# A change to a kernel

A Trainium2 kernel in Tile for eight cores. Each change is traced through the code before it is run; then its result is given, and at the end why.

## The inputs

From the reference program:

~~~python
D_MODEL = 1024
BATCH = 1
SEQ = 256
DEPTH = 1
CHUNK = 64
D_A = D_MODEL
CONV_A_WIDTH = 31
D_B = D_MODEL
CONV_B_WIDTH = 3
D_C = D_MODEL
POOL_WINDOWS = (2, 4, 8, 16)
N_POOL_GROUPS = len(POOL_WINDOWS)
GROUP_C = D_C // N_POOL_GROUPS
N_BRANCHES = 3
IN_COLS = 2 * D_A + 3 * D_B + D_C + N_BRANCHES * D_MODEL
N_EXPERTS = 16
N_EXPERT_GROUPS = 4
EXPERTS_PER_GROUP = N_EXPERTS // N_EXPERT_GROUPS
TOP_K = 2
D_EXPERT = D_MODEL // 2
LN_EPS = 1e-5
DEEPNORM_ALPHA = (2 * DEPTH) ** 0.25
DEEPNORM_BETA = (8 * DEPTH) ** -0.25
kernel_name = "hybrid_conv_pool_gated_moe_trunk"
_drawn_inputs = setup_float32
def setup_float32(seed: int = 0) -> dict:
    key = jax.random.key(0)
    ks = jax.random.split(key, 24)
    f32 = jnp.float32
    def nrm(k, shape, scale):
        return jax.random.normal(k, shape, f32) * scale
    L = DEPTH
    return {
        "x": nrm(ks[0], (BATCH, SEQ, D_MODEL), 1.0),
        "w_in": nrm(ks[1], (L, D_MODEL, IN_COLS), D_MODEL ** -0.5),
        "b_in": nrm(ks[2], (L, IN_COLS), 0.01),
        "conv_a_w": nrm(ks[3], (L, CONV_A_WIDTH, D_A), CONV_A_WIDTH ** -0.5),
        "conv_a_b": nrm(ks[4], (L, D_A), 0.01),
        "ln_a_g": 1.0 + nrm(ks[5], (L, D_A), 0.01),
        "ln_a_b": nrm(ks[6], (L, D_A), 0.01),
        "w_a_out": nrm(ks[7], (L, D_A, D_MODEL), D_A ** -0.5 * DEEPNORM_BETA),
        "conv_b_w": nrm(ks[8], (L, CONV_B_WIDTH, D_B), CONV_B_WIDTH ** -0.5),
        "w_b_out": nrm(ks[9], (L, D_B, D_MODEL), D_B ** -0.5 * DEEPNORM_BETA),
        "w_c_group": nrm(ks[10], (L, N_POOL_GROUPS, GROUP_C, GROUP_C), GROUP_C ** -0.5 * DEEPNORM_BETA),
        "c_scale": 1.0 + nrm(ks[11], (L, D_C), 0.01),
        "w_o": nrm(ks[12], (L, D_MODEL, D_MODEL), D_MODEL ** -0.5 * DEEPNORM_BETA),
        "b_o": nrm(ks[13], (L, D_MODEL), 0.01),
        "ln1_g": 1.0 + nrm(ks[14], (L, D_MODEL), 0.01),
        "ln1_b": nrm(ks[15], (L, D_MODEL), 0.01),
        "w_router": nrm(ks[16], (D_MODEL, N_EXPERTS), D_MODEL ** -0.5),
        "b_router": nrm(ks[17], (N_EXPERTS,), 0.01),
        "w_exp_gate": nrm(ks[18], (L, N_EXPERTS, D_MODEL, D_EXPERT), D_MODEL ** -0.5),
        "w_exp_up": nrm(ks[19], (L, N_EXPERTS, D_MODEL, D_EXPERT), D_MODEL ** -0.5),
        "w_exp_down": nrm(ks[20], (L, N_EXPERTS, D_EXPERT, D_MODEL), D_EXPERT ** -0.5 * DEEPNORM_BETA),
        "ln2_g": 1.0 + nrm(ks[21], (L, D_MODEL), 0.01),
        "ln2_b": nrm(ks[22], (L, D_MODEL), 0.01),
    }
def setup_float32(seed=0):
    import zlib
    import numpy as np
    out = dict(_drawn_inputs(seed))
    spreads = {}
    factors = {'b_in': 4.28,
     'conv_a_b': 4.279,
     'ln_a_g': 8.0,
     'ln_a_b': 8.0,
     'c_scale': 8.0,
     'b_o': 3.445,
     'ln1_g': 3.01,
     'ln2_g': 5.504,
     'ln2_b': 5.652}
    for name, (base, spread) in spreads.items():
        noise = np.random.default_rng([zlib.crc32(name.encode()), seed]).standard_normal(out[name].shape)
        drawn = base * np.exp(spread * noise) if base else spread * noise
        out[name] = __import__('jax').numpy.asarray(drawn.astype(out[name].dtype))
    for name, factor in factors.items():
        out[name] = (out[name] * factor).astype(out[name].dtype)
    return out
def setup_inputs():
    return {k: jnp.asarray(v).astype(jnp.bfloat16) for k, v in setup_float32(0).items()}
~~~

## The kernel

This version passes the check below. Parts that the changes do not touch are left out, as marked.

~~~python
import numpy as np
import ml_dtypes
import concourse.bass as bass
from concourse import mybir
DT = mybir.dt
BF, F16, F32, I32 = DT.bfloat16, DT.float16, DT.float32, DT.int32
ALU = mybir.AluOpType
ACT = mybir.ActivationFunctionType
AX = mybir.AxisListType
ALL = ("core_a", "core_b", "hbm")
GROUPS = [list(range(8))]
ALPHA = 2.0 ** 0.25
EPS = 1e-5
CAP = 64
FAR = 1000.0
def input_shard_spec():
    return {
        "conv_a_w": (None, None, ALL),
        "conv_a_b": (None, ALL),
        "ln_a_g": (None, ALL),
        "ln_a_b": (None, ALL),
        "w_a_out": (None, None, ALL),
# ... lines 23 to 32 left out
def _pool_tables():
    t = np.arange(256)
    mats = np.zeros((4, 128, 2, 256), np.float32)
    inv = np.zeros((4, 256), np.float32)
    for g, w in enumerate((2, 4, 8, 16)):
        cnt = np.minimum(t + 1, w)
        m = ((t[:, None] <= t[None, :]) & (t[:, None] > t[None, :] - w)).astype(np.float32)
        m -= np.diag(cnt.astype(np.float32))
        mats[g] = m.reshape(2, 128, 256).transpose(1, 0, 2)
        inv[g] = 1.0 / cnt
    return mats, inv
def kernel(tc, ins, outs):
    nc = tc.nc
    V, S, P, T = nc.vector, nc.scalar, nc.gpsimd, nc.tensor
    out = outs[0]
    pid = nc.partition_id()
    grp = pid // 2
    def after(inst, dep, why):
        tc.add_manual_dep(inst.ins, dep.ins.name,
                          mybir.DependencyInfo(mybir.DependencyClass.Sync, mybir.DependencyReason.DATA), reason=why)
    mats, inv = _pool_tables()
    mats_d = nc.inline_tensor(mats.astype(ml_dtypes.bfloat16).reshape(4 * 128, 512), name="poolmat")
    inv_d = nc.inline_tensor(inv, name="poolinv")
    eye = np.eye(128, dtype=np.float32)
    idx = np.arange(128)
    jj, bp = idx // 32, idx % 32
    same = (bp[:, None] == bp[None, :]).astype(np.float32) / 4.0
    sel = (np.arange(4)[:, None] == jj[None, :]).astype(np.float32)
    tri = (idx[:, None] < idx[None, :]).astype(np.float32) - FAR * eye
    idb_d = nc.inline_tensor(eye.astype(ml_dtypes.bfloat16), name="identb")
    own = np.stack([(idx[:, None] % 16 + 16 * b == np.arange(32)[None, :]) for b in range(2)], 1).astype(np.float32).reshape(128, 64)
    c16 = np.concatenate([eye, np.broadcast_to(np.arange(CAP, dtype=np.float32) - FAR, (128, CAP)),
                          eye * ALPHA], 1)
    c16_lo = (eye * ALPHA - (eye * ALPHA).astype(np.float16).astype(np.float32))
    c16_d = nc.inline_tensor(np.concatenate([c16, c16_lo, tri, np.ones((128, 128), np.float32), own], 1).astype(np.float16), name="c16")
    cf_d = nc.inline_tensor(same, name="cf32")
    sel_d = nc.inline_tensor(sel.astype(ml_dtypes.bfloat16), name="selln2")
    ENG = mybir.EngineType
    with tc.sbuf_pool(name="w", bufs=1) as W, tc.sbuf_pool(name="act", bufs=1) as A, \
            tc.tile_pool(name="ps", bufs=1, space=bass.MemoryType.PSUM) as PS:
        NST = 12 + 32
        sta_in = A.tile([128, 12], F32, name="sta_in")
        sta = A.tile([128, 8, 12], F32, name="sta")
        aT_in = A.tile([128, 256], F16, name="aT_in")
        aT = A.tile([128, 8, 256], F16, name="aT")
        yb_in = A.tile([128, 256], BF, name="yb_in")
        ybT = A.tile([128, 8, 256], BF, name="ybT")
        mg_in = A.tile([128, 256], F16, name="mg_in")
        mgT = A.tile([128, 8, 256], F16, name="mgT")
        st1_in = A.tile([128, NST], F32, name="st1_in")
        st1 = A.tile([128, 8, NST], F32, name="st1")
        x1_in = A.tile([128, 2, 128], F16, name="x1_in")
        x1 = A.tile([128, 2, 8, 128], F16, name="x1")
        y_in = A.tile([128, 4, 2, 256], F16, name="y_in")
        yr = [A.tile([128, 1024], F16, name=f"yr{h}") for h in range(2)]
        o_in = A.tile([128, 256], BF, name="o_in")
        og = A.tile([128, 8, 256], BF, name="og")
        slots = [(sta, sta), (aT, aT), (ybT, ybT), (mgT, mgT), (st1, st1), (x1, x1),
                 ("y0", 0), ("y1", 0), ("o0", og), ("o1", og)]
        shared = [sta, aT, ybT, mgT, st1, x1, yr[0], yr[1], og]
        with tc.collective(replica_groups=GROUPS, shared_outs=[t[:] for t in shared], sems=len(slots)) as cc, \
                tc.manual_schedule(engines={ENG.PE, ENG.Activation, ENG.DVE, ENG.SP, ENG.Pool}):
            sem = {}
            for (k, _), sm_ in zip(slots, cc.sems):
                sem[k if isinstance(k, str) else id(k)] = sm_
            def gather(dst, src, pat="R p f -> S p R f", sizes=None):
                s_ = sem[id(dst)]
                inc = cc.remote_dma_broadcast_einops(dst[:], src[:], remote_sem=s_, repeat=pat, sizes=sizes)
                return lambda: cc.wait_inc(s_, inc, acquire=[dst[:]])
            def gatherT(dst, src):
                return gather(dst, src, "R (p o) f -> S (R p) o f", {"o": 8})
            xs = ins["x"][0]
            x_sb = A.tile([128, 2, 1024], BF, name="x_sb")
# ... lines 106 to 108 left out
            ident = W.tile([128, 128], BF, name="ident")
            S.dma_start(out=ident[:], in_=idb_d[:, :])
            rows = W.tile([40, 128], BF, name="rows")
# ... lines 112 to 114 left out
            brow = W.tile([1, 4, 128], BF, name="brow")
            S.dma_start(out=brow[:, 0, :], in_=ins["conv_a_b"][:, :])
            rows2 = W.tile([8, 128], BF, name="rows2")
# ... lines 118 to 125 left out
            def load_win(name, col0, ncols, off):
                t = W.tile([128, 8, ncols], BF, name="w_" + name, tag="tag_" + name)
                d = nc.sync.dma_start(out=t[:], in_=w_in[:, bass.ds(col0 + off, ncols)].rearrange("(o p) c -> p o c", p=128))
                wt[name] = t
                return d
            load_win("ag", 1024, 128, pid * 128)
            load_win("av", 0, 128, pid * 128)
            load_win("xb", 4096, 128, pid * 128)
            load_win("cc", 3072, 128, pid * 128)
            load_win("bb", 2048, 128, pid * 128)
            load_win("c", 5120, 256, grp * 256)
            load_win("g0", 6144, 128, pid * 128)
            c16_sb = W.tile([128, 768], F16, name="c16_sb")
            P.dma_start(out=c16_sb[:], in_=c16_d[:, :])
            P.dma_start(out=brow[:, 1, :], in_=ins["b_o"][:, :])
            for i, nm in enumerate(("ln1_g", "ln1_b")):
                P.dma_start(out=brow[:, 2 + i, :], in_=ins[nm][:, bass.ds(pid * 128, 128)])
            wro = W.tile([128, 16], BF, name="wro")
            P.dma_start(out=wro[:], in_=ins["w_router"][bass.ds(pid * 128, 128), :])
            ident16, iota = c16_sb[:, 0:128], c16_sb[:, 128:128 + CAP]
            tri_sb, ones16 = c16_sb[:, 448:576], c16_sb[:, 576:704]
            xres = A.tile([128, 2, 128], BF, name="xres")
            P.tensor_copy(xres[:], x_sb[:, :, bass.ds(pid * 128, 128)])
            ones_row = W.tile([1, 128], BF, name="ones_row")
            V.memset(ones_row[:], 1.0)
            warm = W.tile([128, 512], BF, name="warm")
            V.memset(warm[:], 0.0)
            mhalf = W.tile([128, 2], F32, name="mhalf")
            V.memset(mhalf[:], -0.5)
            onesf = W.tile([128, 128], F32, name="onesf")
            V.memset(onesf[:], 1.0)
            epsc = W.tile([128, 1], F32, name="epsc")
            V.memset(epsc[:], EPS)
            apad = A.tile([128, 288], F16, name="apad")
            V.memset(apad[:, 0:32], 0.0)
            u = A.tile([128, 260], F32, name="u")
            V.memset(u[:, 0:2], 0.0)
            dsc = W.tile([128, 8], F32, name="dsc")
            S.activation(dsc[:, 0:2], mhalf[:], ACT.Sigmoid)
            def trt(shape, dt, nm):
                return PS.tile(shape, dt, name=nm, tag="tr", bufs=2)
            def pjt(shape, nm):
                return PS.tile(shape, F32, name=nm, tag="pj", bufs=3)
            def smt(shape, nm, dt=F32):
                return PS.tile(shape, dt, name=nm, tag="sm")
            def warmup(n, dep=None):
                wps = PS.tile([128, 512], F32, name="wps", tag="conv1")
                for i in range(n):
                    m = T.matmul(wps[:], lhsT=warm[:, 0:128], rhs=warm[:], start=True, stop=True)
                    if i == 0 and dep is not None:
                        after(m, dep, "warm")
            warmup(8)
            xT = A.tile([128, 8, 256], BF, name="xT")
# ... lines 179 to 184 left out
            vec = W.tile([128, 48], F32, name="vec")
            vec2 = W.tile([128, 8], F32, name="vec2")
# ... lines 187 to 189 left out
            def col(i):
                return vec[:, i:i + 1] if i < 40 else vec2[:, i - 40:i - 39]
            diag = [W.tile([128, 128], BF, name=f"diag{k}") for k in range(31)]
            def build(k0, k1):
                for k in range(k0, k1):
                    if k % 3 == 2:
                        S.mul(diag[k][:], ident[:], col(RW_A + k))
                    else:
                        V.tensor_scalar(diag[k][:], ident[:], col(RW_A + k), None, op0=ALU.mult)
            build(0, 9)
            def proj(name):
                ps = pjt([128, 256], "ps_" + name)
                for o in range(8):
                    T.matmul(ps[:], lhsT=wt[name][:, o, :], rhs=xT[:, o, :], start=(o == 0), stop=(o == 7))
                return ps
            ps = proj("ag")
            sg = A.tile([128, 256], F32, name="sg")
# ... lines 207 to 212 left out
            pc = [PS.tile([128, 128], F32, name=f"pc{b}", tag=("conv0", "tr")[b], bufs=1 + b) for b in range(2)]
            for b in range(2):
                for k in range(31):
                    T.matmul(pc[b][:], lhsT=apad[:, b * 128 + k:b * 128 + k + 128], rhs=diag[k][:],
                             start=(k == 0), stop=False)
                T.matmul(pc[b][:], lhsT=ones_row[:], rhs=brow[:, 0, :], start=False, stop=True)
                bn = V.bn_stats(sta_in[:, 6 * b:6 * b + 6], pc[b][:])
            gather(sta, sta_in)()
            d = load_win("g1", 7168, 128, pid * 128)
            after(d, bn, "pace")
            load_win("g2", 8192, 128, pid * 128)
            pm = W.tile([128, 2, 256], BF, name="pm")
            nc.sync.dma_start(out=pm[:], in_=mats_d[bass.ds(grp * 128, 128), :].rearrange("p (b t) -> p b t", b=2))
            wc = W.tile([128, 2, 128], BF, name="wc")
            nc.sync.dma_start(out=wc[:], in_=ins["w_c_group"][0, 0].rearrange("(o p) c -> p o c", p=128))
            invr = W.tile([1, 256], F32, name="invr")
            nc.sync.dma_start(out=invr[:], in_=inv_d[bass.ds(grp, 1), :])
            wr = W.tile([128, 8, 16], BF, name="wr")
            g1k = W.tile([128, 2, 8], BF, name="g1k")
            brr = W.tile([1, 16], BF, name="brr")
            same_t = W.tile([128, 128], F32, name="same_t")
            sel_sb = W.tile([4, 128], BF, name="sel_sb")
            lnr = W.tile([4, 2, 256], BF, name="lnr")
            nc.sync.dma_start(out=wr[:], in_=ins["w_router"].rearrange("(p k) e -> p k e", k=8))
            for i, nm in enumerate(("ln1_g", "ln1_b")):
                nc.sync.dma_start(out=g1k[:, i, :], in_=ins[nm].rearrange("o (p k) -> (o p) k", k=8))
            nc.sync.dma_start(out=brr[:], in_=ins["b_router"][None, :])
            def late_loads():
                nc.sync.dma_start(out=same_t[:], in_=cf_d[:, :])
                nc.sync.dma_start(out=sel_sb[:], in_=sel_d[:, :])
                for i, nm in enumerate(("ln2_g", "ln2_b")):
                    nc.sync.dma_start(out=lnr[:, i, :], in_=ins[nm].rearrange("o (j c) -> (o j) c", j=4))
            def load_out(nm):
                t = W.tile([128, 8, 128], BF, name="o_" + nm)
                d = nc.sync.dma_start(out=t[:], in_=ins[nm][0].rearrange("(p o) c -> p o c", o=8))
                return t, d
# ... lines 249 to 251 left out
            xb = A.tile([128, 256], F32, name="xb")
# ... lines 253 to 259 left out
            def ln_coeffs(src, nm):
                mv = A.tile([128, 2, 2], F32, name=f"mv{nm}")
                agg = []
                for b in range(2):
                    agg.append(V.bn_aggr(mv[:, b, :], src[:, :, 6 * b:6 * b + 6]))
                rs = A.tile([128, 2], F32, name=f"rs{nm}")
                V.tensor_scalar(rs[:], mv[:, :, 1], EPS, None, op0=ALU.add)
                P.tensor_tensor(rs[:], rs[:], mhalf[:], op=ALU.pow)
                return mv, rs, agg[0]
            mva, rsa, _ = ln_coeffs(sta, "a")
            gbw = W.tile([128, 16], F32, name="gbw")
            P.tensor_scalar(gbw[:], wro[:], col(R_G1), None, op0=ALU.mult)
            g16 = W.tile([128, 2, 16], F16, name="g16")
# ... lines 273 to 275 left out
            xh = A.tile([128, 2, 128], F16, name="xh")
# ... lines 277 to 280 left out
            sz = A.tile([128, 256], F32, name="sz")
            z = A.tile([128, 256], F32, name="z")
# ... lines 283 to 285 left out
            cv = A.tile([128, 256], F32, name="cv")
# ... lines 287 to 289 left out
            cu = A.tile([128, 2, 256], F16, name="cu")
# ... lines 291 to 297 left out
            V.scalar_tensor_tensor(cv[:], u[:, 2:258], col(RW_B + 2), cv[:], op0=ALU.mult, op1=ALU.add)
            ybo = V.scalar_tensor_tensor(yb_in[:], psbb[:], col(R_BI + 2), cv[:], op0=ALU.add, op1=ALU.mult)
            w_yb = gatherT(ybT, yb_in)
            gk = W.tile([128, 2, 8, 16], F32, name="gk")
            for i in range(2):
                P.tensor_tensor(gk[:, i], wr[:], g1k[:, i, :].unsqueeze(2).broadcast_to([128, 8, 16]), op=ALU.mult)
            sow = A.tile([128, 2, 2, 32], F16, name="sow")
            P.memset(sow[:], 0.0)
            for hl in range(2):
                for b in range(2):
                    P.tensor_copy(sow[:, hl, b, 16 * b:16 * b + 16], c16_sb[:, bass.ds(192 + hl * 128 + pid * 16, 16)])
            yov = A.tile([128, 4, 2, 256], F16, name="yov")
            P.memset(yov[:], 0.0)
            gkr = W.tile([128, 32], F32, name="gkr")
            w_aT()
            w_yb()
            wo, d = load_out("w_o")
            after(d, ybo, "pace")
            late_loads()
            gts = []
            def gate(i):
                ps = proj(f"g{i}")
                g_ = A.tile([128, 256], F32, name=f"gt{i}")
                S.activation(g_[:], ps[:], ACT.Sigmoid, bias=col(R_BI + 6 + i))
                gts.append(g_)
            gate(0)
            V.tensor_reduce(gkr[:].rearrange("p (a e) -> p a e", a=2), gk[:].rearrange("p a k e -> p a e k"), AX.X, ALU.add)
            invb_p = smt([128, 256], "invb_p")
            T.matmul(invb_p[:], lhsT=onesf[0:1, :], rhs=invr[:], start=True, stop=True)
            invb = W.tile([128, 256], F32, name="invb")
            S.copy(invb[:], invb_p[:])
            gate(1)
            gate(2)
            pl = A.tile([128, 2, 256], F16, name="pl")
            for h in range(2):
                ps = pjt([128, 256], "ps_pl")
                for b in range(2):
                    T.matmul(ps[:], lhsT=cu[:, b, h * 128:(h + 1) * 128], rhs=pm[:, b, :],
                             start=(b == 0), stop=(b == 1))
                V.tensor_tensor(pl[:, h, :], ps[:], invb[:], op=ALU.mult)
# ... lines 338 to 344 left out
            ta = A.tile([128, 256], F32, name="ta")
            V.tensor_tensor(ta[:], psa[:], gts[0][:], op=ALU.mult)
            acc = A.tile([128, 256], F32, name="acc")
# ... lines 348 to 352 left out
            tb = A.tile([128, 256], F32, name="tb")
# ... lines 354 to 359 left out
            woT = W.tile([128, 8, 128], BF, name="woT")
# ... lines 361 to 366 left out
            lnb = W.tile([128, 2, 256], F32, name="lnb")
# ... lines 368 to 370 left out
            gb1 = W.tile([128, 2, 128], F32, name="gb1")
# ... lines 372 to 374 left out
            pwr = PS.tile([128, 8, 32], F32, name="pwr", tag="conv0")
            for o in range(8):
                T.matmul(pwr[:, o, :], lhsT=woT[:, o, :], rhs=g16[:].rearrange("p a e -> p (a e)"), start=True, stop=True)
            wrs = W.tile([128, 8, 16], F32, name="wrs")
            wrl = W.tile([128, 8, 16], F32, name="wrl")
            wrx = W.tile([128, 8, 32], BF, name="wrx")
# ... lines 381 to 388 left out
            boc = A.tile([128, 1], F32, name="boc")
            V.tensor_copy(boc[:], pxr[:, 2, 0:1])
            xrT = A.tile([128, 256], F32, name="xrT")
            V.tensor_scalar(xrT[:], pxr[:, 0:2, :].rearrange("p b t -> p (b t)"), ALPHA, boc[:], op0=ALU.mult, op1=ALU.add)
            S.copy(gb1[:], pgb[:])
            gw = A.tile([128, 2, 16], F32, name="gw")
            bwb = A.tile([128, 16], F32, name="bwb")
            V.tensor_copy(gw[:].rearrange("p a e -> p (a e)"), pgw[:])
            V.tensor_tensor(bwb[:], gw[:, 1, :], pbr[:], op=ALU.add)
            S.copy(lnb[:], pln[:])
            warmup(7)
            h1 = A.tile([128, 2, 128], F32, name="h1")
            lrl = A.tile([128, 2, 16], F32, name="lrl")
            lrv = st1_in[:, 12:44].rearrange("p (b e) -> p b e", b=2)
            pmr = smt([128, 2, 16], "pmr")
            for b in range(2):
                pmx = PS.tile([128, 128], F32, name=f"pmx{b}", tag=f"conv{b}")
                T.matmul(pmx[:], lhsT=ones_row[:], rhs=brow[:, 1, :], start=True, stop=False)
                for o in range(8):
                    T.matmul(pmx[:], lhsT=mgT[:, o, b * 128:(b + 1) * 128], rhs=wo[:, o, :],
                             start=False, stop=(o == 7))
                if b == 1:
                    for c in range(2):
                        T.matmul(pmr[:, c, :], lhsT=xrT[:, c * 128:(c + 1) * 128], rhs=gbw[:], start=True, stop=False)
                        for o in range(8):
                            for q in range(2):
                                T.matmul(pmr[:, c, :], lhsT=mgT[:, o, c * 128:(c + 1) * 128], rhs=wrx[:, o, 16 * q:16 * q + 16],
                                         start=False, stop=(o == 7 and q == 1))
                V.scalar_tensor_tensor(h1[:, b, :], xres[:, b, :], ALPHA, pmx[:], op0=ALU.mult, op1=ALU.add)
                s1o = V.bn_stats(st1_in[:, 6 * b:6 * b + 6], h1[:, b, :])
            s1o = S.copy(lrv, pmr[:])
            gather(st1, st1_in)()
            h1g = A.tile([128, 2, 128], F32, name="h1g")
            V.tensor_tensor(h1g[:], h1[:], gb1[:, 0:1, :].broadcast_to([128, 2, 128]), op=ALU.mult)
            mvx, rsx, mvx_i = ln_coeffs(st1, "x")
            nmu = A.tile([128, 2], F32, name="nmu")
            V.tensor_scalar(nmu[:], mvx[:, :, 0], -1.0, None, op0=ALU.mult)
            l = A.tile([128, 2, 16], F32, name="l")
            V.tensor_reduce(l[:].rearrange("p b e -> p (b e)"), st1[:, :, 12:44].rearrange("p r f -> p f r"), AX.X, ALU.add)
            for b in range(2):
                V.scalar_tensor_tensor(l[:, b, :], gw[:, 0, :], nmu[:, b:b + 1], l[:, b, :], op0=ALU.mult, op1=ALU.add)
            for b in range(2):
                V.scalar_tensor_tensor(l[:, b, :], l[:, b, :], rsx[:, b:b + 1], bwb[:], op0=ALU.mult, op1=ALU.add)
            mx = A.tile([128, 2, 1], F32, name="mx")
            V.tensor_reduce(mx[:], l[:], AX.X, ALU.max)
            V.scalar_tensor_tensor(h1g[:, 0, :], gb1[:, 0, :], nmu[:, 0:1], h1g[:, 0, :], op0=ALU.mult, op1=ALU.add)
            lt = V.tensor_tensor(l[:], l[:], mx[:].broadcast_to([128, 2, 16]), op=ALU.subtract)
            V.scalar_tensor_tensor(h1g[:, 1, :], gb1[:, 0, :], nmu[:, 1:2], h1g[:, 1, :], op0=ALU.mult, op1=ALU.add)
            for b in range(2):
                xo = V.scalar_tensor_tensor(x1_in[:, b, :], h1g[:, b, :], rsx[:, b:b + 1], gb1[:, 1, :], op0=ALU.mult, op1=ALU.add)
            w_x1 = gather(x1, x1_in, "R p b c -> S p b R c")
            wg = [W.tile([128, 8, 512], BF, name=f"wg{e}") for e in range(2)]
            wu = [W.tile([128, 8, 512], BF, name=f"wu{e}") for e in range(2)]
            wd = [[W.tile([128, 4, 256], BF, name=f"wd{e}{q}") for q in range(4)] for e in range(2)]
            chunks = []
            for e in range(2):
                for t, nm in ((wg, "w_exp_gate"), (wu, "w_exp_up")):
                    s_ = ins[nm][0, e].rearrange("(o p) c -> p o c", p=128)
                    for h in range(2):
                        chunks.append((t[e][:, 4 * h:4 * h + 4, :], s_[:, 4 * h:4 * h + 4, :]))
            for q in range(4):
                for e in range(2):
                    s_ = ins["w_exp_down"][0, e].rearrange("(o p) c -> p o c", p=128)
                    chunks.append((wd[e][q][:], s_[:, :, 256 * q:256 * q + 256]))
            gates_at = {2: mgo, 4: s1o, 6: xo}
            for i, (o_, i_) in enumerate(chunks):
                d = nc.sync.dma_start(out=o_, in_=i_)
                if i in gates_at:
                    after(d, gates_at[i], "pace")
            ex = A.tile([128, 8, 2, 2], F32, name="ex")
            S.activation(ex[:].rearrange("p a b c -> p (a b c)"), l[:].rearrange("p b e -> p (b e)"), ACT.Exp)
            S.activation(dsc[:, 4:6], ex[:, 0, 0, :], ACT.Silu, scale=0.0)
            own = bass.ds(pid * 2, 2)
            exo = A.tile([128, 2, 2], F32, name="exo")
            P.tensor_copy(exo[:], ex[:].rearrange("p (b g) i j -> p b (g i j)", b=2)[:, :, own])
            hi = A.tile([128, 8, 2], F32, name="hi")
            lo = A.tile([128, 8, 2], F32, name="lo")
            V.tensor_tensor(hi[:], ex[:, :, :, 0], ex[:, :, :, 1], op=ALU.max)
            V.tensor_tensor(lo[:], ex[:, :, :, 0], ex[:, :, :, 1], op=ALU.min)
            t1 = A.tile([128, 8], F32, name="t1")
            t2 = A.tile([128, 8], F32, name="t2")
            t3 = A.tile([128, 8], F32, name="t3")
# ... lines 471 to 474 left out
            sc = A.tile([128, 2, 4], F32, name="sc")
            scf = sc[:].rearrange("p b g -> p (b g)")
            V.tensor_tensor(scf, t1[:], t2[:], op=ALU.add)
            cm = A.tile([128, 8, 4], F32, name="cm")
            V.tensor_tensor(cm[:], ex[:].rearrange("p a b c -> p a (b c)"), t2[:].unsqueeze(2).broadcast_to([128, 8, 4]), op=ALU.is_ge)
            best = A.tile([128, 2, 1], F32, name="best")
            V.tensor_reduce(best[:], sc[:], AX.X, ALU.max)
            V.tensor_tensor(sc[:], sc[:], best[:].broadcast_to([128, 2, 4]), op=ALU.is_ge)
            msk = A.tile([128, 2, 2], F16, name="msk")
# ... lines 484 to 486 left out
            cw = A.tile([128, 2, 2], F32, name="cw")
# ... lines 488 to 493 left out
            pcn = PS.tile([1, 2], F32, name="pcn", tag="conv0")
# ... lines 495 to 497 left out
            oh = A.tile([128, 4, CAP], F16, name="oh")
            V.tensor_tensor(oh[:], iota.unsqueeze(1).broadcast_to([128, 4, CAP]),
                            pps[:].rearrange("p b e -> p (b e)").unsqueeze(2).broadcast_to([128, 4, CAP]), op=ALU.is_equal)
            cnt = A.tile([1, 1], I32, name="cnt")
            V.tensor_reduce(cnt[:], pcn[:], AX.X, ALU.max)
            pos = A.tile([128, 2, 2], F32, name="pos")
            S.copy(pos[:], pps[:])
            w_x1()
            ohw = A.tile([128, 4, CAP], F16, name="ohw")
            P.tensor_tensor(ohw[:], oh[:], cw[:].rearrange("p b e -> p (b e)").unsqueeze(2).broadcast_to([128, 4, CAP]), op=ALU.mult)
            xg = A.tile([128, 8, 2 * CAP], F16, name="xg")
            for hh, (o0, n, tg, eng) in enumerate(((0, 3, "tr", S), (3, 2, "tr", V), (5, 2, "conv1", S), (7, 1, "sm", V))):
                pxg = PS.tile([128, n, 2 * CAP], F32, name="pxg", tag=tg, bufs=2 if tg == "tr" else 1)
# ... lines 511 to 516 left out
            with tc.If(nrt > CAP, preferred_fallthrough_block=False):
                cwo = A.tile([128, 2, 2], F32, name="cwo")
                far = A.tile([128, 2, 2], F32, name="far")
# ... lines 520 to 523 left out
                xa = A.tile([128, 8, 256], F16, name="xa")
# ... lines 525 to 529 left out
                with tc.For_i(0, 8) as it:
# ... lines 531 to 533 left out
                    for nm, tg, pp in (("w_exp_gate", "ag", pgo), ("w_exp_up", "av", puo)):
                        wo_ = W.tile([128, 8, 128], BF, name="wov_" + tg, tag="tag_" + tg)
# ... lines 536 to 539 left out
                    so_ = A.tile([128, 256], F32, name="so_")
                    ho = A.tile([128, 256], F16, name="ho")
                    S.activation(so_[:], pgo[:], ACT.Silu)
                    V.tensor_tensor(ho[:], so_[:], puo[:], op=ALU.mult)
                    wd_ = W.tile([128, 4, 256], BF, name="wov_d", tag="tag_xb")
# ... lines 545 to 552 left out
            hT = A.tile([128, 2, 4, CAP], F16, name="hT")
            sw = A.tile([128, 2, 128], F16, name="sw")
            for e in range(2):
# ... lines 556 to 567 left out
                sl = A.tile([128, 4, CAP], F32, name="sl", bufs=2)
# ... lines 569 to 571 left out
            pz = PS.tile([128, 256], F32, name="pz", tag="conv0")
            for b in range(2):
                for hl in range(2):
                    for j in range(4):
                        T.matmul(pz[32 * j:32 * j + 32, :], lhsT=sow[:, hl, b, :],
                                 rhs=x1[:, b, 2 * j:2 * j + 2, :].rearrange("p r c -> p (r c)"),
                                 start=(b == 0 and hl == 0), stop=False, skip_group_check=True)
            ys = [A.tile([128, 256], F16, name=f"ys{q}") for q in range(4)]
            w_y = []
            evac = (S.copy, V.tensor_copy)
            for h in range(2):
                for i in range(2):
                    q = 2 * h + i
                    pdn = pjt([128, 256], f"pdn{q}")
                    for d in range(4):
                        for e in range(2):
                            T.matmul(pdn[e * CAP:(e + 1) * CAP, :], lhsT=hT[:, e, d, :], rhs=wd[e][q][:, d, :],
                                     start=(d == 0), stop=(d == 3))
                    evac[i](ys[q][:], pdn[:])
                pscs = []
                for b in range(2):
                    for i in range(2):
                        q = 2 * h + i
                        tg = "tr" if b == 0 else ("pj", "sm")[i]
                        psc = PS.tile([128, 256], F32, name="psc", tag=tg, bufs={"tr": 2, "pj": 3, "sm": 1}[tg])
                        T.matmul(psc[:], lhsT=ident16, rhs=yov[:, q, b, :], start=True, stop=False)
                        pscs.append((psc, b, i, q))
                for psc, b, i, q in pscs:
                    T.matmul(psc[:], lhsT=sw[:, b, :], rhs=ys[q][:], start=False, stop=True)
                    evac[i](y_in[:, q, b, :], psc[:])
                inc = cc.remote_dma_broadcast_einops(
                    yr[h][:], y_in[:, 2 * h:2 * h + 2].rearrange("p j b c -> p (j b c)"),
                    remote_sem=sem[f"y{h}"], rearrange="R (S p) f -> S (R p) f")
                w_y.append((sem[f"y{h}"], inc, yr[h]))
            for s_, inc, t_ in w_y:
                cc.wait_inc(s_, inc, acquire=[t_[:]])
            warmup(8)
            for b in range(2):
                for j in range(4):
                    T.matmul(pz[32 * j:32 * j + 32, :], lhsT=c16_sb[:, 704 + 32 * b:736 + 32 * b],
                             rhs=yr[j // 2][:, (j % 2) * 512 + b * 256:(j % 2) * 512 + b * 256 + 256],
                             start=False, stop=(b == 1), skip_group_check=True)
            st = A.tile([128, 6], F32, name="st")
            V.bn_stats(st[:], pz[:])
            mv = A.tile([128, 2], F32, name="mv2")
            V.bn_aggr(mv[:], st[:])
            V.scalar_tensor_tensor(mv[:, 1:2], mv[:, 0:1], mv[:, 0:1], mv[:, 1:2], op0=ALU.mult, op1=ALU.add)
            pst = smt([128, 2], "pst")
            T.matmul(pst[:], lhsT=same_t[:], rhs=mv[:], start=True, stop=True)
            nv = A.tile([128, 1], F32, name="nv")
            mm = A.tile([128, 2], F32, name="mm")
            V.tensor_copy(mm[:, 0:1], pst[:, 0:1])
            V.scalar_tensor_tensor(nv[:], mm[:, 0:1], mm[:, 0:1], pst[:, 1:2], op0=ALU.mult, op1=ALU.subtract)
            rs2 = A.tile([128, 1], F32, name="rs2")
            S.activation(rs2[:], nv[:], ACT.Sqrt, scale=-1.0, bias=epsc[:])
            on = A.tile([128, 256], F32, name="on")
            V.scalar_tensor_tensor(on[:], pz[:], mm[:, 0:1], lnb[:, 0, :], op0=ALU.subtract, op1=ALU.mult)
            rr2 = A.tile([128, 1], F32, name="rr2")
            V.reciprocal(rr2[:], rs2[:])
            V.scalar_tensor_tensor(o_in[:], on[:], rr2[:], lnb[:, 1, :], op0=ALU.mult, op1=ALU.add)
            outv = out[0].rearrange("(b p) (j c) -> p j b c", b=2, j=4)
            for h in range(2):
                inc = cc.remote_dma_broadcast_einops(
                    og[:, 4 * h:4 * h + 4, :], o_in[64 * h:64 * h + 64, :],
                    remote_sem=sem[f"o{h}"], repeat="R (q p) c -> S (R p) q c", sizes={"q": 4})
                cc.wait_inc(sem[f"o{h}"], inc, acquire=[og[:, 4 * h:4 * h + 4, :]])
                for b in range(2):
                    (nc.sync if b else S).dma_start(
                        out=outv[:, 2 * h:2 * h + 2, b, :],
                        in_=og[:, 4 * h:4 * h + 4, :].rearrange("p (j b) c -> p j b c", b=2)[:, :, b, :])
~~~

## The check

Each version is built for the chip and then run in the instruction-level simulator with its race detector on. The run must end, and the outputs must be finite and agree with the reference within bounds. A version can fail by a data race, a semaphore race, a deadlock, NaN or inf, wrong values, a read of memory that it has not written, or a refusal by the build. The simulator fills memory that was never written with NaN and refuses most reads of bytes that still belong to an earlier tile. Tile gives a tile its slot at its first write; tiles of one tag take their slots in the order in which the code first writes them, while other ready work may be reordered; a deadlock over slots is found when the kernel is built. The race detector takes semaphore waits and drains, with what follows from them, as order. Queue order serves between TensorE's matmuls and transposes, except in the row-tile case below; on another engine it does not order a compute instruction's write after an earlier compute instruction's read, whatever the distance. It also counts as data races, when nothing orders them, two engines on one PSUM bank and 32-partition quadrant, reads included; two matmuls from different row tiles of one tiling mode into one bank and quadrant; and two Pool instructions in which different Q7 cores both read or both write the same 16 partitions, the cores being counted from each operand's start partition. A wait on an engine's compute instruction covers its earlier compute instructions. Most reads of SBUF or PSUM bytes last written under another tensor's name are refused, padding included.

## Change 1, to the kernel above

~~~diff
--- before.py
+++ after.py
@@ -52,7 +52,8 @@
                           mybir.DependencyInfo(mybir.DependencyClass.Sync, mybir.DependencyReason.DATA), reason=why)
     mats, inv = _pool_tables()
     mats_d = nc.inline_tensor(mats.astype(ml_dtypes.bfloat16).reshape(4 * 128, 512), name="poolmat")
-    inv_d = nc.inline_tensor(inv, name="poolinv")
+    inv_hi = inv.astype(np.float16)
+    inv_d = nc.inline_tensor(np.stack([inv_hi, (inv - inv_hi.astype(np.float32)).astype(np.float16)], 1).reshape(4, 512), name="poolinv")
     eye = np.eye(128, dtype=np.float32)
     idx = np.arange(128)
     jj, bp = idx // 32, idx % 32
@@ -61,10 +62,8 @@
     tri = (idx[:, None] < idx[None, :]).astype(np.float32) - FAR * eye
     idb_d = nc.inline_tensor(eye.astype(ml_dtypes.bfloat16), name="identb")
     own = np.stack([(idx[:, None] % 16 + 16 * b == np.arange(32)[None, :]) for b in range(2)], 1).astype(np.float32).reshape(128, 64)
-    c16 = np.concatenate([eye, np.broadcast_to(np.arange(CAP, dtype=np.float32) - FAR, (128, CAP)),
-                          eye * ALPHA], 1)
-    c16_lo = (eye * ALPHA - (eye * ALPHA).astype(np.float16).astype(np.float32))
-    c16_d = nc.inline_tensor(np.concatenate([c16, c16_lo, tri, np.ones((128, 128), np.float32), own], 1).astype(np.float16), name="c16")
+    c16_d = nc.inline_tensor(np.concatenate(
+        [np.broadcast_to(np.arange(CAP, dtype=np.float32) - FAR, (128, CAP)), tri, own], 1).astype(np.float16), name="c16")
     cf_d = nc.inline_tensor(same, name="cf32")
     sel_d = nc.inline_tensor(sel.astype(ml_dtypes.bfloat16), name="selln2")
     ENG = mybir.EngineType
@@ -83,13 +82,13 @@
         st1 = A.tile([128, 8, NST], F32, name="st1")
         x1_in = A.tile([128, 2, 128], F16, name="x1_in")
         x1 = A.tile([128, 2, 8, 128], F16, name="x1")
-        y_in = A.tile([128, 4, 2, 256], F16, name="y_in")
-        yr = [A.tile([128, 1024], F16, name=f"yr{h}") for h in range(2)]
+        y_in = [A.tile([128, 2, 256], F16, name=f"y_in{q}") for q in range(4)]
+        yr = [A.tile([128, 2, 256], F16, name=f"yr{q}") for q in range(4)]
         o_in = A.tile([128, 256], BF, name="o_in")
-        og = A.tile([128, 8, 256], BF, name="og")
+        og = [A.tile([128, 4, 256], BF, name=f"og{h}") for h in range(2)]
         slots = [(sta, sta), (aT, aT), (ybT, ybT), (mgT, mgT), (st1, st1), (x1, x1),
-                 ("y0", 0), ("y1", 0), ("o0", og), ("o1", og)]
-        shared = [sta, aT, ybT, mgT, st1, x1, yr[0], yr[1], og]
+                 ("y0", 0), ("y1", 0), ("y2", 0), ("y3", 0), ("o0", 0), ("o1", 0)]
+        shared = [sta, aT, ybT, mgT, st1, x1, *yr, *og]
         with tc.collective(replica_groups=GROUPS, shared_outs=[t[:] for t in shared], sems=len(slots)) as cc, \
                 tc.manual_schedule(engines={ENG.PE, ENG.Activation, ENG.DVE, ENG.SP, ENG.Pool}):
             sem = {}
@@ -135,15 +134,25 @@
             load_win("bb", 2048, 128, pid * 128)
             load_win("c", 5120, 256, grp * 256)
             load_win("g0", 6144, 128, pid * 128)
-            c16_sb = W.tile([128, 768], F16, name="c16_sb")
+            pm = W.tile([128, 2, 256], BF, name="pm")
+            nc.sync.dma_start(out=pm[:], in_=mats_d[bass.ds(grp * 128, 128), :].rearrange("p (b t) -> p b t", b=2))
+            wc = W.tile([128, 2, 128], BF, name="wc")
+            nc.sync.dma_start(out=wc[:], in_=ins["w_c_group"][0, 0].rearrange("(o p) c -> p o c", p=128))
+            c16_sb = W.tile([128, 256], F16, name="c16_sb")
             P.dma_start(out=c16_sb[:], in_=c16_d[:, :])
             P.dma_start(out=brow[:, 1, :], in_=ins["b_o"][:, :])
             for i, nm in enumerate(("ln1_g", "ln1_b")):
                 P.dma_start(out=brow[:, 2 + i, :], in_=ins[nm][:, bass.ds(pid * 128, 128)])
             wro = W.tile([128, 16], BF, name="wro")
             P.dma_start(out=wro[:], in_=ins["w_router"][bass.ds(pid * 128, 128), :])
-            ident16, iota = c16_sb[:, 0:128], c16_sb[:, 128:128 + CAP]
-            tri_sb, ones16 = c16_sb[:, 448:576], c16_sb[:, 576:704]
+            iota, tri_sb, own_sb = c16_sb[:, 0:CAP], c16_sb[:, 64:192], c16_sb[:, 192:256]
+            al_hi = float(np.float16(ALPHA))
+            id16 = W.tile([128, 3, 128], F16, name="id16")
+            for i, v in enumerate((1.0, al_hi, ALPHA - al_hi)):
+                P.tensor_scalar(id16[:, i, :], ident[:], v, None, op0=ALU.mult)
+            ident16 = id16[:, 0, :]
+            ones16 = W.tile([128, 128], F16, name="ones16")
+            P.memset(ones16[:], 1.0)
             xres = A.tile([128, 2, 128], BF, name="xres")
             P.tensor_copy(xres[:], x_sb[:, :, bass.ds(pid * 128, 128)])
             ones_row = W.tile([1, 128], BF, name="ones_row")
@@ -221,12 +230,8 @@
             d = load_win("g1", 7168, 128, pid * 128)
             after(d, bn, "pace")
             load_win("g2", 8192, 128, pid * 128)
-            pm = W.tile([128, 2, 256], BF, name="pm")
-            nc.sync.dma_start(out=pm[:], in_=mats_d[bass.ds(grp * 128, 128), :].rearrange("p (b t) -> p b t", b=2))
-            wc = W.tile([128, 2, 128], BF, name="wc")
-            nc.sync.dma_start(out=wc[:], in_=ins["w_c_group"][0, 0].rearrange("(o p) c -> p o c", p=128))
-            invr = W.tile([1, 256], F32, name="invr")
-            nc.sync.dma_start(out=invr[:], in_=inv_d[bass.ds(grp, 1), :])
+            invr = W.tile([1, 2, 256], F16, name="invr")
+            nc.sync.dma_start(out=invr[:], in_=inv_d[bass.ds(grp, 1), :].rearrange("o (a t) -> o a t", a=2))
             wr = W.tile([128, 8, 16], BF, name="wr")
             g1k = W.tile([128, 2, 8], BF, name="g1k")
             brr = W.tile([1, 16], BF, name="brr")
@@ -305,7 +310,7 @@
             P.memset(sow[:], 0.0)
             for hl in range(2):
                 for b in range(2):
-                    P.tensor_copy(sow[:, hl, b, 16 * b:16 * b + 16], c16_sb[:, bass.ds(192 + hl * 128 + pid * 16, 16)])
+                    P.tensor_copy(sow[:, hl, b, 16 * b:16 * b + 16], id16[:, 1 + hl, bass.ds(pid * 16, 16)])
             yov = A.tile([128, 4, 2, 256], F16, name="yov")
             P.memset(yov[:], 0.0)
             gkr = W.tile([128, 32], F32, name="gkr")
@@ -323,7 +328,8 @@
             gate(0)
             V.tensor_reduce(gkr[:].rearrange("p (a e) -> p a e", a=2), gk[:].rearrange("p a k e -> p a e k"), AX.X, ALU.add)
             invb_p = smt([128, 256], "invb_p")
-            T.matmul(invb_p[:], lhsT=onesf[0:1, :], rhs=invr[:], start=True, stop=True)
+            for a_ in range(2):
+                T.matmul(invb_p[:], lhsT=ones16[0:1, :], rhs=invr[:, a_, :], start=(a_ == 0), stop=(a_ == 1))
             invb = W.tile([128, 256], F32, name="invb")
             S.copy(invb[:], invb_p[:])
             gate(1)
@@ -396,11 +402,11 @@
             V.tensor_copy(gw[:].rearrange("p a e -> p (a e)"), pgw[:])
             V.tensor_tensor(bwb[:], gw[:, 1, :], pbr[:], op=ALU.add)
             S.copy(lnb[:], pln[:])
-            warmup(7)
+            warmup(5)
             h1 = A.tile([128, 2, 128], F32, name="h1")
             lrl = A.tile([128, 2, 16], F32, name="lrl")
             lrv = st1_in[:, 12:44].rearrange("p (b e) -> p b e", b=2)
-            pmr = smt([128, 2, 16], "pmr")
+            pmr = smt([128, 2, 32], "pmr")
             for b in range(2):
                 pmx = PS.tile([128, 128], F32, name=f"pmx{b}", tag=f"conv{b}")
                 T.matmul(pmx[:], lhsT=ones_row[:], rhs=brow[:, 1, :], start=True, stop=False)
@@ -409,14 +415,14 @@
                              start=False, stop=(o == 7))
                 if b == 1:
                     for c in range(2):
-                        T.matmul(pmr[:, c, :], lhsT=xrT[:, c * 128:(c + 1) * 128], rhs=gbw[:], start=True, stop=False)
+                        T.matmul(pmr[:, c, 0:16], lhsT=xrT[:, c * 128:(c + 1) * 128], rhs=gbw[:], start=True, stop=False)
+                        T.matmul(pmr[:, c, 16:32], lhsT=warm[:, 0:128], rhs=warm[:, 0:16], start=True, stop=False, skip_group_check=True)
                         for o in range(8):
-                            for q in range(2):
-                                T.matmul(pmr[:, c, :], lhsT=mgT[:, o, c * 128:(c + 1) * 128], rhs=wrx[:, o, 16 * q:16 * q + 16],
-                                         start=False, stop=(o == 7 and q == 1))
+                            T.matmul(pmr[:, c, :], lhsT=mgT[:, o, c * 128:(c + 1) * 128], rhs=wrx[:, o, :],
+                                     start=False, stop=(o == 7), skip_group_check=True)
                 V.scalar_tensor_tensor(h1[:, b, :], xres[:, b, :], ALPHA, pmx[:], op0=ALU.mult, op1=ALU.add)
                 s1o = V.bn_stats(st1_in[:, 6 * b:6 * b + 6], h1[:, b, :])
-            s1o = S.copy(lrv, pmr[:])
+            s1o = V.tensor_reduce(lrv, pmr[:].rearrange("p b (q e) -> p b e q", q=2), AX.X, ALU.add)
             gather(st1, st1_in)()
             h1g = A.tile([128, 2, 128], F32, name="h1g")
             V.tensor_tensor(h1g[:], h1[:], gb1[:, 0:1, :].broadcast_to([128, 2, 128]), op=ALU.mult)
@@ -431,11 +437,11 @@
                 V.scalar_tensor_tensor(l[:, b, :], l[:, b, :], rsx[:, b:b + 1], bwb[:], op0=ALU.mult, op1=ALU.add)
             mx = A.tile([128, 2, 1], F32, name="mx")
             V.tensor_reduce(mx[:], l[:], AX.X, ALU.max)
-            V.scalar_tensor_tensor(h1g[:, 0, :], gb1[:, 0, :], nmu[:, 0:1], h1g[:, 0, :], op0=ALU.mult, op1=ALU.add)
             lt = V.tensor_tensor(l[:], l[:], mx[:].broadcast_to([128, 2, 16]), op=ALU.subtract)
-            V.scalar_tensor_tensor(h1g[:, 1, :], gb1[:, 0, :], nmu[:, 1:2], h1g[:, 1, :], op0=ALU.mult, op1=ALU.add)
-            for b in range(2):
-                xo = V.scalar_tensor_tensor(x1_in[:, b, :], h1g[:, b, :], rsx[:, b:b + 1], gb1[:, 1, :], op0=ALU.mult, op1=ALU.add)
+            for b in range(2):
+                P.scalar_tensor_tensor(h1g[:, b, :], gb1[:, 0, :], nmu[:, b:b + 1], h1g[:, b, :], op0=ALU.mult, op1=ALU.add)
+            for b in range(2):
+                xo = P.scalar_tensor_tensor(x1_in[:, b, :], h1g[:, b, :], rsx[:, b:b + 1], gb1[:, 1, :], op0=ALU.mult, op1=ALU.add)
             w_x1 = gather(x1, x1_in, "R p b c -> S p b R c")
             wg = [W.tile([128, 8, 512], BF, name=f"wg{e}") for e in range(2)]
             wu = [W.tile([128, 8, 512], BF, name=f"wu{e}") for e in range(2)]
@@ -444,13 +450,13 @@
             for e in range(2):
                 for t, nm in ((wg, "w_exp_gate"), (wu, "w_exp_up")):
                     s_ = ins[nm][0, e].rearrange("(o p) c -> p o c", p=128)
-                    for h in range(2):
-                        chunks.append((t[e][:, 4 * h:4 * h + 4, :], s_[:, 4 * h:4 * h + 4, :]))
+                    for h in range(4):
+                        chunks.append((t[e][:, 2 * h:2 * h + 2, :], s_[:, 2 * h:2 * h + 2, :]))
             for q in range(4):
                 for e in range(2):
                     s_ = ins["w_exp_down"][0, e].rearrange("(o p) c -> p o c", p=128)
                     chunks.append((wd[e][q][:], s_[:, :, 256 * q:256 * q + 256]))
-            gates_at = {2: mgo, 4: s1o, 6: xo}
+            gates_at = {3: mgo, 8: s1o, 12: xo}
             for i, (o_, i_) in enumerate(chunks):
                 d = nc.sync.dma_start(out=o_, in_=i_)
                 if i in gates_at:
@@ -579,37 +585,32 @@
             ys = [A.tile([128, 256], F16, name=f"ys{q}") for q in range(4)]
             w_y = []
             evac = (S.copy, V.tensor_copy)
-            for h in range(2):
-                for i in range(2):
-                    q = 2 * h + i
-                    pdn = pjt([128, 256], f"pdn{q}")
+            for q in range(4):
+                pdn = pjt([128, 256], f"pdn{q}")
+                for e in range(2):
                     for d in range(4):
-                        for e in range(2):
-                            T.matmul(pdn[e * CAP:(e + 1) * CAP, :], lhsT=hT[:, e, d, :], rhs=wd[e][q][:, d, :],
-                                     start=(d == 0), stop=(d == 3))
-                    evac[i](ys[q][:], pdn[:])
+                        T.matmul(pdn[e * CAP:(e + 1) * CAP, :], lhsT=hT[:, e, d, :], rhs=wd[e][q][:, d, :],
+                                 start=(d == 0), stop=(d == 3))
+                evac[q % 2](ys[q][:], pdn[:])
                 pscs = []
                 for b in range(2):
-                    for i in range(2):
-                        q = 2 * h + i
-                        tg = "tr" if b == 0 else ("pj", "sm")[i]
-                        psc = PS.tile([128, 256], F32, name="psc", tag=tg, bufs={"tr": 2, "pj": 3, "sm": 1}[tg])
-                        T.matmul(psc[:], lhsT=ident16, rhs=yov[:, q, b, :], start=True, stop=False)
-                        pscs.append((psc, b, i, q))
-                for psc, b, i, q in pscs:
-                    T.matmul(psc[:], lhsT=sw[:, b, :], rhs=ys[q][:], start=False, stop=True)
-                    evac[i](y_in[:, q, b, :], psc[:])
+                    tg = (("tr", "tr"), ("conv1", "sm"))[q % 2][b]
+                    psc = PS.tile([128, 256], F32, name="psc", tag=tg, bufs={"tr": 2, "conv1": 1, "sm": 1}[tg])
+                    T.matmul(psc[:], lhsT=ident16, rhs=yov[:, q, b, :], start=True, stop=False)
+                    pscs.append(psc)
+                for b in range(2):
+                    T.matmul(pscs[b][:], lhsT=sw[:, b, :], rhs=ys[q][:], start=False, stop=True)
+                    evac[b](y_in[q][:, b, :], pscs[b][:])
                 inc = cc.remote_dma_broadcast_einops(
-                    yr[h][:], y_in[:, 2 * h:2 * h + 2].rearrange("p j b c -> p (j b c)"),
-                    remote_sem=sem[f"y{h}"], rearrange="R (S p) f -> S (R p) f")
-                w_y.append((sem[f"y{h}"], inc, yr[h]))
+                    yr[q][:].rearrange("p b c -> p (b c)"), y_in[q][:].rearrange("p b c -> p (b c)"),
+                    remote_sem=sem[f"y{q}"], rearrange="R (S p) f -> S (R p) f")
+                w_y.append((sem[f"y{q}"], inc, yr[q]))
             for s_, inc, t_ in w_y:
                 cc.wait_inc(s_, inc, acquire=[t_[:]])
             warmup(8)
-            for b in range(2):
-                for j in range(4):
-                    T.matmul(pz[32 * j:32 * j + 32, :], lhsT=c16_sb[:, 704 + 32 * b:736 + 32 * b],
-                             rhs=yr[j // 2][:, (j % 2) * 512 + b * 256:(j % 2) * 512 + b * 256 + 256],
+            for j in range(4):
+                for b in range(2):
+                    T.matmul(pz[32 * j:32 * j + 32, :], lhsT=own_sb[:, 32 * b:32 * b + 32], rhs=yr[j][:, b, :],
                              start=False, stop=(b == 1), skip_group_check=True)
             st = A.tile([128, 6], F32, name="st")
             V.bn_stats(st[:], pz[:])
@@ -630,12 +631,15 @@
             V.reciprocal(rr2[:], rs2[:])
             V.scalar_tensor_tensor(o_in[:], on[:], rr2[:], lnb[:, 1, :], op0=ALU.mult, op1=ALU.add)
             outv = out[0].rearrange("(b p) (j c) -> p j b c", b=2, j=4)
+            w_o = []
             for h in range(2):
                 inc = cc.remote_dma_broadcast_einops(
-                    og[:, 4 * h:4 * h + 4, :], o_in[64 * h:64 * h + 64, :],
+                    og[h][:], o_in[64 * h:64 * h + 64, :],
                     remote_sem=sem[f"o{h}"], repeat="R (q p) c -> S (R p) q c", sizes={"q": 4})
-                cc.wait_inc(sem[f"o{h}"], inc, acquire=[og[:, 4 * h:4 * h + 4, :]])
+                w_o.append(inc)
+            for h in range(2):
+                cc.wait_inc(sem[f"o{h}"], w_o[h], acquire=[og[h][:]])
                 for b in range(2):
                     (nc.sync if b else S).dma_start(
                         out=outv[:, 2 * h:2 * h + 2, b, :],
-                        in_=og[:, 4 * h:4 * h + 4, :].rearrange("p (j b) c -> p j b c", b=2)[:, :, b, :])
+                        in_=og[h][:].rearrange("p (j b) c -> p j b c", b=2)[:, :, b, :])
~~~

### Trace

1. Hunks in order.
 - `inv_d` becomes fp16 high and low halves, shape (4, 512).
 - `c16_d` shrinks to iota 64, tri 128, own 64: 256 columns.
 - `y_in` and `yr` become four tiles each; `og` becomes two; `slots` grows from 10 to 12.
 - `pm` and `wc` load earlier; `id16` and `ones16` are built on Pool; `iota, tri_sb, own_sb` are re-indexed.
 - `invr` becomes [1, 2, 256] fp16. `sow` copies from `id16`. `invb_p` takes two matmuls.
 - `warmup(7)` becomes `warmup(5)`.
 - `pmr` widens to [128, 2, 32], with a zero matmul on columns 16:32, one wide matmul per `o`, and a DVE reduce into `lrv`.
 - The `h1g` and `x1_in` updates move to Pool.
 - Expert chunks grow from 16 to 24; `gates_at` becomes {3, 8, 12}.
 - The down projection, `psc` and the sends go per q; tag "conv1" replaces "pj" for some `psc` tiles.
 - `pz` reads `own_sb` and `yr[j]`; the `og` sends are both issued before either wait.

2. Constants. The stack on axis 1 gives (4, 2, 256), so row `grp` is 256 high values and then 256 low ones, and "o (a t) -> o a t" with a=2 recovers them. The two matmuls add 1·hi and 1·lo into one bank, start only at `a_ == 0`, with both operands fp16 on one partition. The sum restores 1/cnt to well below bf16 precision. `ones16` is written by `P.memset(ones16[:], 1.0)` before this use. Closed.

3. Offsets in `c16_sb`: iota 0:64, tri 64:192, own 192:256, which is 256 in all. Old own at 704 + 32b becomes `own_sb[:, 32 * b:32 * b + 32]`, the same data. Old identity 0:128, alpha-high at 192 and alpha-low at 320 become `id16` planes 0, 1 and 2. Values: `al_hi` is ALPHA rounded to fp16, and ALPHA - al_hi rounds as the old low table did. `sow` for hl=0 and hl=1 reads planes 1 and 2 at `pid * 16`, at most 112 + 16 = 128. Each Pool copy keeps its partitions, so every Q7 core reads its own 16. Omitted lines that use `ones16` or `c16_sb` cannot be checked.

4. Collective names. `slots` has six tensors, y0..y3, o0 and o1: 12, and `sems=len(slots)` follows. Each key is sent once and waited once: `w_y` holds four triples, `w_o` two counts. No wait shares a semaphore with another send. For j=3, b=1, the old column was 512 + 256 = 768 of `yr[1]`; now it is `yr[3][:, 1, :]`, sent from `y_in[3]` in (b c) order. The same block. The `og[h]` view with (j b), b=2 is the old slice 4h:4h+4. Closed.

5. `psc` tags. q=0 and q=2 use both "tr" slots; q=1 and q=3 use "conv1" and "sm". Is any slot awaited for ever? For q=0 both `psc` tiles are first written, then evacuated by ACT and DVE before q=2 needs them. For q=3 the q=1 pair has been evacuated likewise, and the later `warmup(8)` takes "conv1" after q=3 is read. No cycle in the printed lines.

6. `pdn`: for e=0 the output is partitions 0:64, for e=1 64:128. The Trainium skill says a first matmul clears written bits over the bank for the quadrants written. Start of e=1 therefore clears quadrants 2 and 3 only, and e=0 has finished anyway. Closed.

7. Pool moves. `P.scalar_tensor_tensor` takes `gb1`, `nmu`, `h1g`, `rsx` and `x1_in`, all SBUF, so Pool's lack of a PSUM port does not matter. Each instruction covers partitions 0:128 on every operand, so a core reads only its own partitions, and tile dependencies cover the operands written earlier. `xo` is now the last of the four moved Pool instructions, b=1; chunk 12 waits on it. The gate indices 3, 8 and 12 lie below 24. Closed.

8. `pmr`. The tile is 2·32·4 = 256 bytes per partition, so both c blocks and all 32 columns lie in one bank. For c=0 the order on TensorE is:
 - M1: `T.matmul(pmr[:, c, 0:16], lhsT=xrT[...], rhs=gbw[:], start=True, stop=False)`
 - M2: `T.matmul(pmr[:, c, 16:32], lhsT=warm[:, 0:128], rhs=warm[:, 0:16], start=True, stop=False, skip_group_check=True)`
 - M3..M10: `T.matmul(pmr[:, c, :], ..., rhs=wrx[:, o, :], start=False, ...)`.
 Question: does M1's partial sum survive M2's start?

9. By the Trainium skill's PSUM page, a matmul with the first flag clears the written bits of the whole 2 KiB bank on every quadrant it writes, whichever columns it addresses; a later matmul without the flag overwrites where the bit is clear. Run for c=0:
 - After M1: columns 0:16 hold the residual term, bits set.
 - After M2, which writes 128 partitions and so all four quadrants: all bits of the bank clear, then 16:32 set with zeros. Columns 0:16 keep their data with bits clear.
 - M3 (o=0): columns 0:16 clear, so overwritten by mgT·wrx high; 16:32 add to zero.
 - M4, a middle trip, and M10 (o=7): bits set everywhere in 0:32, so both halves accumulate.
 The xrT·gbw term is gone. For c=1 (columns 32:64), M1 and M2 repeat the loss; their clears leave the finished data of c=0 in place.

10. Can the loss be masked? Before the diff there was one start per c, M1's own, and every later matmul had start=False on the same 16 columns, so the term stayed. Now `V.tensor_reduce(lrv, pmr[:].rearrange("p b (q e) -> p b e q", q=2), AX.X, ALU.add)` adds columns e and 16+e, neither holding the residual. `skip_group_check=True` changes no bits. `lrv` enters `st1`, is summed over eight cores into `l`, and nothing printed adds the term back.

11. Size. `xrT` is ALPHA·x plus the output bias, and `gbw` is the router weight times the ln1 gain. With x of unit scale, ALPHA 1.19 and router weights of scale 1/32 over 1024 rows, the missing logit part has spread about 1.19 times a gain near 3 before normalisation: a leading part of each logit. The mean correction in `l` still assumes it is there. Expert group choice and softmax weights change for many tokens, so the outputs move by far more than rounding. All values stay finite: M3 overwrites with real numbers.

12. Could something be met earlier? The `pmr` readers and writers are ordered by tile dependencies, all its columns are written before the reduce, and the reduce takes one PSUM input. No race, unwritten read or slot cycle was found in steps 2 to 7. The loss in step 9 depends only on TensorE program order, so it occurs on every schedule. The forecast is wrong, finite values.

Verdict before the run: it gives wrong values (chance of passing: 6 in 100).

### Result

The version was refused by the build.

~~~text
ValueError: I-729: Engine Pool is invalid for TensorScalarPtr instruction. Must be DVE. A scalar_tensor_tensor runs only on the Vector engine (DVE), and the compiler refuses the program. Use nc.vector.scalar_tensor_tensor
~~~

## Trying a fix

The message, which is whole, says that `scalar_tensor_tensor` runs only on DVE. Change 1 set it off by moving two such lines to Pool, writing `h1g` and `x1_in`, twice each over b; step 7 weighed only memory and cores. A repair keeps the work on Pool by splitting each into `tensor_scalar` and `tensor_tensor`, forms the passing kernel runs there. Behind it lies step 9's loss: the start on `pmr[:, c, 16:32]` clears the bits of columns 0:16, so o=0 overwrites xrT·gbw. One 32-column start is needed, so `gbx` pads `gbw` with 16 zero columns and the warm matmul goes. Last, `ones16` was a slice and became a tile; left-out lines likely use it bare, so it is bound to a slice again.

~~~diff
--- before.py
+++ after.py
@@ -152,6 +152,7 @@
                 P.tensor_scalar(id16[:, i, :], ident[:], v, None, op0=ALU.mult)
             ident16 = id16[:, 0, :]
-            ones16 = W.tile([128, 128], F16, name="ones16")
-            P.memset(ones16[:], 1.0)
+            ones16_t = W.tile([128, 128], F16, name="ones16")
+            P.memset(ones16_t[:], 1.0)
+            ones16 = ones16_t[:]
             xres = A.tile([128, 2, 128], BF, name="xres")
             P.tensor_copy(xres[:], x_sb[:, :, bass.ds(pid * 128, 128)])
@@ -275,4 +276,7 @@
             gbw = W.tile([128, 16], F32, name="gbw")
             P.tensor_scalar(gbw[:], wro[:], col(R_G1), None, op0=ALU.mult)
+            gbx = W.tile([128, 32], F32, name="gbx")
+            P.memset(gbx[:, 16:32], 0.0)
+            P.tensor_scalar(gbx[:, 0:16], wro[:], col(R_G1), None, op0=ALU.mult)
             g16 = W.tile([128, 2, 16], F16, name="g16")
             P.tensor_copy(g16[:, 0, :], gbw[:])
@@ -416,9 +420,8 @@
                 if b == 1:
                     for c in range(2):
-                        T.matmul(pmr[:, c, 0:16], lhsT=xrT[:, c * 128:(c + 1) * 128], rhs=gbw[:], start=True, stop=False)
-                        T.matmul(pmr[:, c, 16:32], lhsT=warm[:, 0:128], rhs=warm[:, 0:16], start=True, stop=False, skip_group_check=True)
+                        T.matmul(pmr[:, c, :], lhsT=xrT[:, c * 128:(c + 1) * 128], rhs=gbx[:], start=True, stop=False)
                         for o in range(8):
                             T.matmul(pmr[:, c, :], lhsT=mgT[:, o, c * 128:(c + 1) * 128], rhs=wrx[:, o, :],
-                                     start=False, stop=(o == 7), skip_group_check=True)
+                                     start=False, stop=(o == 7))
                 V.scalar_tensor_tensor(h1[:, b, :], xres[:, b, :], ALPHA, pmx[:], op0=ALU.mult, op1=ALU.add)
                 s1o = V.bn_stats(st1_in[:, 6 * b:6 * b + 6], h1[:, b, :])
@@ -439,8 +442,11 @@
             V.tensor_reduce(mx[:], l[:], AX.X, ALU.max)
             lt = V.tensor_tensor(l[:], l[:], mx[:].broadcast_to([128, 2, 16]), op=ALU.subtract)
-            for b in range(2):
-                P.scalar_tensor_tensor(h1g[:, b, :], gb1[:, 0, :], nmu[:, b:b + 1], h1g[:, b, :], op0=ALU.mult, op1=ALU.add)
-            for b in range(2):
-                xo = P.scalar_tensor_tensor(x1_in[:, b, :], h1g[:, b, :], rsx[:, b:b + 1], gb1[:, 1, :], op0=ALU.mult, op1=ALU.add)
+            gmu = A.tile([128, 2, 128], F32, name="gmu")
+            for b in range(2):
+                P.tensor_scalar(gmu[:, b, :], gb1[:, 0, :], nmu[:, b:b + 1], None, op0=ALU.mult)
+                P.tensor_tensor(h1g[:, b, :], h1g[:, b, :], gmu[:, b, :], op=ALU.add)
+            for b in range(2):
+                P.tensor_scalar(gmu[:, b, :], h1g[:, b, :], rsx[:, b:b + 1], None, op0=ALU.mult)
+                xo = P.tensor_tensor(x1_in[:, b, :], gmu[:, b, :], gb1[:, 1, :], op=ALU.add)
             w_x1 = gather(x1, x1_in, "R p b c -> S p b R c")
             wg = [W.tile([128, 8, 512], BF, name=f"wg{e}") for e in range(2)]
~~~

No Pool `scalar_tensor_tensor` remains, and both replacement forms already run on Pool with the same partitions on every operand. Each c block of `pmr` now has one start over all 32 columns, so the residual survives and the zero half adds nothing; the group check is back on. `gmu` and `gbx` add 1152 bytes per partition. What remains is a fault in left-out lines, in the per-q sends or in the `psc` slots, none of which was reached before. Chance of passing: 77 in 100.

The patched version passed the check.

The run confirms that the patched version builds and passes; it was not run on a chip. It cures the refusal and keeps both updates on Pool, giving up the fused form and the zero matmul. The `pmr` and `ones16` hunks were tested only together with the rest; `ones16` rests on a guess at left-out lines. "One 32-column start is needed" is too strict. By the PSUM page, the start on columns 0:16 already clears the bits of 16:32 in the same bank and quadrants, so without the warm matmul the first wide matmul would add in 0:16 and overwrite in 16:32. The padding with `gbx` is one way; no run tried the other. "None of which was reached before" is unsupported: nothing printed shows how far the build had got.

## Why change 1 failed

The refusal depends on instruction kind and engine; no shape, value or order enters, and the rule comes from the message. Before the change, every printed `scalar_tensor_tensor` was a `V.` call, which protected these lines. The second rule is the PSUM page's: a start clears the written bits of its whole bank on the quadrants that it writes, so a partial sum still open there is overwritten. One start per c kept it before.

On a chip. The build refuses this version, so no program exists and nothing reaches a chip.

The trace in hindsight. Step 7 went wrong. It took up `P.scalar_tensor_tensor`, found every operand in SBUF and every core on its own partitions, and closed. It tested operand memory and partitions and assumed that Pool has the instruction at all. The kernel before the change was a sign to ask: in its printed lines Pool's compute calls are `tensor_scalar`, `tensor_tensor`, `tensor_copy` and `memset`. That pattern raises the question; the engine rule itself is stated by the message.

Steps 8 to 11 describe a second fault. The Trainium skill's PSUM page supports the bit arithmetic, but no run showed the wrong values, since the build refused the version first. The patched version does not have it: `xrT` by the padded `gbx` is the one start for each c, over all 32 columns. Step 12 was false in its forecast that the version would end in wrong, finite values: it found nothing earlier because step 7 had passed over the refusal.

To carry over. When a change moves an instruction to another engine, check first that the engine accepts that instruction kind, before its operands' memory and partitions; `scalar_tensor_tensor` is accepted on the Vector engine only.
